# A change to a kernel

A Trainium2 kernel in Tile for eight cores. Each change is traced through the code before it is run; then its result is given, and at the end why.

## The inputs

From the reference program:

~~~python
D_MODEL = 1024
BATCH = 1
SEQ = 512
DEPTH = 2
MIX_WIDTH = D_MODEL
GM_GROUPS = 4
GM_DIM = MIX_WIDTH // 2 // GM_GROUPS
GM_W = GM_GROUPS * GM_DIM
GM_CHUNK = 128
ML_HEADS = 4
ML_DIM = MIX_WIDTH // 2 // ML_HEADS
ML_W = ML_HEADS * ML_DIM
ML_CHUNK = 128
CONV_WIDTH = 4
EV_IN = 2 * GM_W + 4 * ML_W + 2 * ML_HEADS
MLA_HEADS = 8
QK_NOPE = 128
QK_ROPE = 64
V_DIM = 128
Q_LORA = 512
KV_LORA = 256
ROPE_THETA = 10000.0
Q_BLOCK = 128
OD_IN = Q_LORA + KV_LORA + QK_ROPE
PEER_HEADS = 8
N_KEYS = 128
N_EXPERTS = N_KEYS * N_KEYS
PEER_TOPK = 16
PEER_QDIM = 256
PEER_HALF = PEER_QDIM // 2
PEER_BLOCK = 512
EPS = 1e-6
kernel_name = "hybrid_sgu_mlstm_mla_peer_trunk"
~~~

The reference program's inputs, by name, type and shape, before any split over the cores:

~~~text
x: bfloat16 [1, 512, 1024]
norm_mix: bfloat16 [2, 1024]
norm_ffn: bfloat16 [2, 1024]
norm_final: bfloat16 [1024]
ev_w_in: bfloat16 [1, 1024, 3080]
ev_gm_v_gain: bfloat16 [1, 512]
ev_gm_ws: bfloat16 [1, 4, 128, 128]
ev_gm_b: bfloat16 [1, 4, 128]
ev_conv_w: bfloat16 [1, 4, 1024]
ev_conv_b: bfloat16 [1, 1024]
ev_i_bias: bfloat16 [1, 4]
ev_f_bias: bfloat16 [1, 4]
ev_h_gain: bfloat16 [1, 512]
ev_w_out: bfloat16 [1, 1024, 1024]
od_w_in: bfloat16 [1, 1024, 832]
od_q_gain: bfloat16 [1, 512]
od_kv_gain: bfloat16 [1, 256]
od_w_uq: bfloat16 [1, 512, 1536]
od_w_ukv: bfloat16 [1, 256, 2048]
od_w_out: bfloat16 [1, 1024, 1024]
peer_w_q: bfloat16 [2, 1024, 2048]
peer_keys: bfloat16 [2, 8, 2, 128, 128]
peer_u: bfloat16 [2, 16384, 1024]
peer_v: bfloat16 [2, 16384, 1024]
~~~

## The kernel

This version passes the check below. Parts that the changes do not touch are left out, as marked.

~~~python
import numpy as np
import concourse.bass as bass
from concourse import mybir
AF = mybir.ActivationFunctionType
ALU = mybir.AluOpType
AX = mybir.AxisListType
F32 = mybir.dt.float32
BF16 = mybir.dt.bfloat16
F16 = mybir.dt.float16
U32 = mybir.dt.uint32
P = 128
S = 512
D = 1024
KT = 8
EPS = 1e-6
NEG = -1.0e30
GROUPS = [list(range(8))]
ALL8 = ("core_a", "core_b", "hbm")
HEAD4 = ("core_a", "core_b")
def input_shard_spec():
    return {
        "ev_gm_v_gain": (None, HEAD4),
# ... lines 23 to 32 left out
def _tables():
# ... lines 34 to 48 left out
    eye = np.eye(P, dtype=np.float32)
    trim = tri - 1.0
    dup = np.tile(np.eye(64, dtype=np.float32), (2, 2))
    return dict(cs=cs, tri=tri, trim=trim.astype(np.float32), caps=caps, eye=eye, dup=dup)
TAPS = None
KB = 1024
def kernel(tc, ins, outs):
    nc = tc.nc
    V, A, T, G = nc.vector, nc.scalar, nc.tensor, nc.gpsimd
    pid = nc.partition_id()
    half = pid % 2
    head = pid // 2
    tb = {k: nc.inline_tensor(v, name="tbl_" + k) for k, v in _tables().items()}
    def tap(name, ap):
        if TAPS is not None:
            d = nc.dram_tensor("tap_" + name, list(ap.shape), ap.dtype)
            nc.sync.dma_start(out=d[:], in_=ap)
            TAPS[name] = list(ap.shape)
    def load(out, in_, eng=None, slow=False):
        e = eng or nc.sync
        if slow:
            with nc.allow_non_contiguous_dma(reason="small strided load"):
                return e.dma_start(out=out, in_=in_)
        return e.dma_start(out=out, in_=in_)
    def after(inst, dep):
        tc.add_manual_dep(
            inst.ins, dep.ins.name, mybir.DependencyInfo(mybir.DependencyClass.Sync, mybir.DependencyReason.DATA),
            reason="keep bulk loads behind an exchange",
        )
    with (
        tc.tile_pool(name="const", bufs=1) as cp,
        tc.tile_pool(name="arena", bufs=1) as ap_,
        tc.tile_pool(name="psum", bufs=1, space=bass.MemoryType.PSUM) as pp,
    ):
        SIZES = {F32: 4, BF16: 2, F16: 2, U32: 4}
        class Region:
            def __init__(self, lo, hi):
                self.at, self.hi, self.n = int(lo * KB), int(hi * KB), 0
            def t(self, shape, dt, name):
                size = SIZES[dt]
                for d in shape[1:]:
                    size *= d
                off = self.at
                self.at += (size + 31) // 32 * 32
                assert self.at <= self.hi, (name, self.at, self.hi)
                return ap_.tile(shape, dt, name=name, offset=off)
            def ring(self, shape, dt, name, n):
                offs = []
                size = SIZES[dt]
                for d in shape[1:]:
                    size *= d
                for _ in range(n):
                    offs.append(self.at)
                    self.at += (size + 31) // 32 * 32
                assert self.at <= self.hi, (name, self.at, self.hi)
                count = [0]
                def new():
                    k = count[0]
                    count[0] += 1
                    return ap_.tile(shape, dt, name=f"{name}_{k}", offset=offs[k % n])
                return new
        A0, U0, V0, N0, W0, END = 0, 32, 64, 96, 104, 198
        def ps(shape, dt=F32, tag="mm", bufs=4):
            return pp.tile(shape, dt, tag=tag, bufs=bufs, name="ps_" + tag)
        def pt_(shape, dt=F32):
            return ps(shape, dt, tag="tp", bufs=2)
        def ph_(shape, dt=F32):
            return ps(shape, dt, tag="h", bufs=2)
        eye = cp.tile([P, P], F32, name="eye")
        load(eye[:], tb["eye"][:, :], eng=nc.scalar)
        tri = cp.tile([P, P], F32, name="tri")
        ones = cp.tile([P, P], F32, name="ones")
        G.memset(ones[:], 1.0)
        eyeb = cp.tile([P, P], BF16, name="eyeb")
        V.tensor_copy(eyeb[:], eye[:])
        eye16 = cp.tile([P, P], F16, name="eye16")
        V.tensor_copy(eye16[:], eye[:])
        itab = cp.tile([P, P, 8], F16, name="itab")
        G.iota(itab[:], [[1, P], [0, 8]], base=0, channel_multiplier=0, allow_small_or_imprecise_dtypes=True)
        rtab = cp.tile([P, 16, 64], F16, name="rtab")
        G.iota(rtab[:], [[1, 16], [0, 64]], base=0, channel_multiplier=0, allow_small_or_imprecise_dtypes=True)
        epst = cp.tile([P, 1], F32, name="epst")
        V.memset(epst[:], EPS)
        xT = cp.tile([P, KT, 64], F32, name="xT")
        sm = cp.tile([P, 60], F32, name="smallf")
        dum = cp.tile([P, 2], F32, name="dum")
        def gain(i):
            return sm[:, i * 8 : i * 8 + 8]
        def rstd_from(out, ssq, n):
            A.activation(out, ssq, AF.Sqrt, bias=epst[: ssq.shape[0], :], scale=1.0 / n)
            return V.reciprocal(out, out)
        def heat(n):
            pj = ph_([P, S])
            for _ in range(n):
                T.matmul(pj[:], eye16[:], itab[:, 0:64, :].rearrange("p a b -> p (a b)"), start=True, stop=True)
        def warm(func, dep_ap):
            A.activation(dum[0 : dep_ap.shape[0], 0:1], dep_ap, func, bias=epst[0 : dep_ap.shape[0], :], scale=0.0)
        class Norm:
            def __init__(self, R, name, cols, g):
                self.cols, self.g = cols, g
                self.w = cols.stop - cols.start
                self.sq = R.t([P, KT, self.w], F32, "sq" + name)
                self.xg = R.t([P, KT, self.w], F32, "xg" + name)
                self.rs = R.t([P, self.w], F32, "rs" + name)
                self.pq = None
                self.left = KT
            def piece(self, d0, n):
                if self.pq is None:
                    self.pq = pt_([P, self.w])
                d = slice(d0, d0 + n)
                xs = xT[:, d, self.cols]
                V.tensor_tensor(self.sq[:, d, :], xs, xs, op=ALU.mult)
                for j in range(d0, d0 + n):
                    T.matmul(self.pq[:], ones[:], self.sq[:, j, :], start=(self.left == KT), stop=(self.left == 1))
                    self.left -= 1
                V.tensor_tensor(
                    self.xg[:, d, :], xs, gain(self.g)[:, d].unsqueeze(2).broadcast_to([P, n, self.w]), op=ALU.mult
                )
            def done(self, out):
                rstd_from(self.rs[:], self.pq[:], D)
                V.tensor_tensor(out, self.xg[:], self.rs[:].unsqueeze(1).broadcast_to([P, KT, self.w]), op=ALU.mult)
        def halves(R, name, src, n):
            hi = R.t([P, n, 64], F16, name + "hi")
            lo = R.t([P, n, 64], F16, name + "lo")
            V.tensor_copy(hi[:], src)
            V.tensor_tensor(lo[:], src, hi[:], op=ALU.subtract)
            return hi, lo
        def exchange(out, in_, **kw):
            with tc.collective(replica_groups=GROUPS, shared_outs=[out], sems=1) as cc:
                send = cc.remote_dma_broadcast_einops(out, in_, remote_sem=cc.sems[0], **kw)
                return cc.wait_inc(cc.sems[0], send, acquire=[out])
        def out_proj(w, rhs, norm):
            todo = None
            for q in range(4):
                po = ph_([P, 2, 64])
                for e in range(2):
                    dt = q * 2 + e
                    for kk in range(8):
                        rs = rhs(kk)
                        for n, r in enumerate(rs):
                            T.matmul(
                                po[:, e, :], w[:, kk, dt * P : (dt + 1) * P], r,
                                start=(kk == 0 and n == 0), stop=(kk == 7 and n == len(rs) - 1),
                            )
                xs = xT[:, q * 2 : q * 2 + 2, :]
                V.tensor_tensor(xs, po[:], xs, op=ALU.add)
                if todo is not None:
                    norm.piece(todo, 2)
                todo = q * 2
            norm.piece(todo, 2)
        RN = Region(N0, W0)
# ... lines 200 to 202 left out
        def load_wq(l, wq):
            r = []
            for k in range(KT):
                for h in range(2):
                    r.append(load(wq[:, k, h * D : (h + 1) * D], ins["peer_w_q"][l, k * P : (k + 1) * P, h * D : (h + 1) * D]))
            return r
        def prep_keys(l):
            kn = kn_new()
            load(kn[:], ins["peer_keys"][l].rearrange("h p n d -> n (h p) d"))
            kT = kT_new()
            for g in range(2):
                pk = pt_([P, 8, P], BF16)
                for j in range(8):
                    T.transpose(pk[:, j, :], kn[:, g * 8 + j, :], eyeb[:])
                V.tensor_copy(kT[:, g * 8 : g * 8 + 8, :], pk[:])
            return kT
        def load_u(l, at):
            uT = ap_.tile([P, KT, 16 * P], BF16, name=f"uT{l}", offset=at * KB)
            ld = []
            for i in range(4):
                e = slice(i * 512, i * 512 + 512)
                ld.append(nc.sync.dma_start_transpose(out=uT[:, :, e], in_=ins["peer_u"][l, e, :]))
            return uT, ld
        def load_v(l):
            vs = vs_new()
            return vs, [load(vs[:, i, :], ins["peer_v"][l, i * P : (i + 1) * P, :]) for i in range(16)]
        got_g = []
        def peer(l, wq, kT, uT, norm, tail, queried, next_norm):
            gs = [ap_.tile([P, 8, 16, 16], F16, name=f"gs{l}_{c}", offset=(W0 + 4 * c) * KB) for c in range(4)]
            gr = [ap_.tile([P, 8, 16, 16], F16, name=f"gr{l}_{c}", offset=(W0 + 16 + 4 * c) * KB) for c in range(4)]
            hg = ap_.tile([P, 16, S], F16, name=f"hg{l}", offset=(W0 + 32) * KB)
            xall = ap_.tile([P, 8, KT, 64], F16, name=f"xall{l}", offset=(W0 + 48) * KB)
            R1 = Region(W0 + 56, W0 + 72)
            R2 = Region(W0 + 72, W0 + 88)
            xn = R1.t([P, KT, 64], F32, f"xnp{l}")
            norm.done(xn[:])
            hi, lo = halves(R1, f"xp{l}", xn[:], KT)
            arrived = exchange(xall[:], hi[:], repeat="R p k t -> S p R k t")
            vs = tail(l, arrived)
            warm(AF.Gelu_apprx_tanh, hi[:, 7, 0:1])
            qhl = R1.t([P, 16, 2, 64], BF16, f"qhl{l}")
            sc = R1.t([P, 4, 2, P], F32, f"sc{l}")
            sv = R2.t([P, 4, 2, 16], F32, f"sv{l}")
            si = R2.t([P, 4, 2, 16], U32, f"si{l}")
# ... lines 247 to 250 left out
            for hq in range(4):
                pq = ps([P, 4, 64])
                for j in range(4):
                    hp = hq * 4 + j
                    for n in range(2):
                        for k in range(KT):
                            T.matmul(
                                pq[:, j, :], wq[:, k, hp * P : (hp + 1) * P], (hi, lo)[n][:, k, :],
                                start=(k == 0 and n == 0), stop=(k == 7 and n == 1),
                            )
                if hq == 0:
                    heat(12)
                o = qhl[:, hq * 4 : hq * 4 + 4, :, :]
                A.copy(o[:, :, 0, :], pq[:])
                V.tensor_tensor(o[:, :, 1, :], pq[:], o[:, :, 0, :], op=ALU.subtract)
                pS = pt_([P, 2, P])
                for hh in range(2):
                    r = hh * 64
                    for p2 in range(2):
                        hp = (hq * 2 + hh) * 2 + p2
                        for n in range(2):
                            T.matmul(pS[r : r + 64, p2, :], qhl[:, hp, n, :], kT[:, hp, :], start=(n == 0), stop=(n == 1))
                A.copy(sc[:, hq, :, :], pS[:])
                for p2 in range(2):
                    s1 = sc[:, hq, p2, :]
                    wk = wk_new()
# ... lines 277 to 296 left out
                V.max(ts[:, hq, 8:16], wc[:, 0:112])
                V.max_index(tpos[:, hq, 0:8], ts[:, hq, 0:8], cd[:, hq, :])
                V.max_index(tpos[:, hq, 8:16], ts[:, hq, 8:16], wc[:, 0:112])
            queried(arrived)
            meta = R2.t([P, 3, 4, 16], F32, f"meta{l}")
# ... lines 302 to 354 left out
            RO = Region(W0 + 56, W0 + 72)
# ... lines 356 to 359 left out
                def bc(n):
                    return (
                        mT[:, n, c * 16 : c * 16 + 16].rearrange("p (a b) -> p a b", a=2).unsqueeze(2).broadcast_to([P, 2, P, 8])
                    )
# ... lines 364 to 385 left out
            for th in range(2):
                for i0, n in ((0, 8), (8, 4), (12, 4)):
                    for c in (2 * th, 2 * th + 1):
                        hv = hg[:, i0 : i0 + n, :].rearrange("p i (r t) -> p i r t", r=8)[:, :, :, c * 16 : c * 16 + 16]
                        V.tensor_tensor(hv, hv, gr[c][:, :, i0 : i0 + n, :].rearrange("p r i t -> p i r t"), op=ALU.mult)
                cols = slice(th * 32, th * 32 + 32)
                for d0, n in pieces_of[th]:
                    pd = ap_.tile([P, 8, n, 32], F16, name=f"pd{l}_{th}_{d0}", offset=int((W0 + 2 * th * 2 + d0 // 2) * KB))
                    pr = ap_.tile([P, 8, n, 32], F16, name=f"pr{l}_{th}_{d0}", offset=int((W0 + 48 + 4 * th + d0 // 2) * KB))
# ... lines 395 to 414 left out
        RNA = Region(W0 + 85, W0 + 89.5)
        norm_p0 = Norm(RNA, "p0", slice(0, 64), 2)
        R = Region(W0, W0 + 85)
        xf = ins["x"][0]
        xa = R.t([P, 4, D], BF16, "xa")
        xh = R.t([P, KT, S], BF16, "xh")
        xl = R.t([P, KT, S], BF16, "xl")
        w = R.t([P, KT, 776], BF16, "w_in0")
        wo = ap_.tile([P, 8, D], BF16, name="w_out0", offset=V0 * KB)
        rows = R.t([P, P], BF16, "rows")
# ... lines 425 to 429 left out
        vgain = R.t([P, P], BF16, "vgain")
        hgain = R.t([P, P], BF16, "hgain")
        trim = R.t([P, P], F32, "trim")
        for t in range(4):
            load(xa[:, t, :], xf[t * P : (t + 1) * P, :])
        load(rowm[:], ins["norm_mix"].rearrange("l (k p) -> (l k) p", p=P), eng=nc.scalar)
        wi = ins["ev_w_in"][0].rearrange("(k p) c -> p k c", p=P)
        UO, VGO, OO, VO, IO, QO, KO = 0, 128, 256, 384, 512, 520, 648
        def load_w(dst, src):
            load(w[:, :, dst : dst + P], wi[:, :, bass.ds(head * P + src, P)])
        load_w(VO, 2048)
        load(w[:, :, IO : IO + 8], wi[:, :, 3072:3080], slow=True)
        load_w(KO, 1536)
        V.memset(rows[0:64, :], 0.0)
        load(rows[30:34, :], ins["ev_conv_w"][0][:, bass.ds(head * P, P)])
        load(rows[34:38, :], ins["ev_conv_w"][0][:, bass.ds(head * P + 512, P)])
        load(rows[38:39, :], ins["ev_conv_b"][:, bass.ds(head * P, P)])
# ... lines 447 to 457 left out
        for dst, src in ((UO, 0), (VGO, 512), (OO, 2560)):
# ... lines 459 to 465 left out
        for k in range(8):
            load(wo[:, k, :], ins["ev_w_out"][0, k * P : (k + 1) * P, :])
        uT0, _ = load_u(0, U0)
        wq0 = ap_.tile([P, KT, 2048], BF16, name="wq0", offset=A0 * KB)
        load_wq(0, wq0)
        def own(sl, n=P):
            return bass.ds((half if sl == 0 else 3 - half) * n, n)
        send = R.t([P, 8, 2, 2, 64], BF16, "send0")
        recv = R.t([P, 8, 2, 2, 64], BF16, "recv0")
        G.memset(send[:], 0.0)
        zrow = R.t([1, S], F32, "zrow")
        G.memset(zrow[:], 0.0)
        prw = pt_([P, 16], BF16)
        T.transpose(prw[:], rowm[:], eyeb[0:16, 0:16])
        V.tensor_copy(sm[:, 0:16], prw[:])
        ssq = R.t([P, 4], F32, "ssq")
        jk = Region(V0 + 24, V0 + 32).ring([P, D], BF16, "junk", 4)
        for t in range(3):
            A.activation(jk()[:], xa[:, t, :], AF.Square, accum_out=ssq[:, t : t + 1])
        V.scalar_tensor_tensor(
            jk()[:], xa[:, 3, :], 1.0, xa[:, 3, :], op0=ALU.mult, op1=ALU.mult, accum_out=ssq[:, 3:4]
        )
        for k in range(KT):
            ptx = pt_([P, S], BF16)
            for t in range(4):
                T.transpose(ptx[:, t * P : (t + 1) * P], xa[:, t, k * P : (k + 1) * P], eyeb[:])
            A.activation(xh[:, k, :], ptx[:], AF.Copy, scale=sm[:, k : k + 1])
            V.scalar_tensor_tensor(xl[:, k, :], ptx[:], sm[:, k : k + 1], xh[:, k, :], op0=ALU.mult, op1=ALU.subtract)
        rst = R.t([P, 4], F32, "rst")
        rstd_from(rst[:], ssq[:], D)
        warm(AF.Softplus, rst[:, 0:1])
        rso = R.t([P, 2], F32, "rso")
        rsh = R.t([P, 2], F32, "rsh")
        for sl in range(2):
            V.tensor_copy(rso[:, sl : sl + 1], rst[:, own(sl, 1)])
        V.tensor_scalar(rsh[:], rso[:], 0.5, None, op0=ALU.mult)
        va = R.t([P, 4, 129], F32, "va")
        gi = R.t([P, 4, 2], F32, "gi")
        gi_b = R.t([P, 2], F32, "gib")
        V.memset(va[:, :, 128:129], 1.0)
        pvs = [ps([P, 136]) for _ in range(4)]
        for k in range(KT):
            for t in range(4):
                for n, xx in enumerate((xh, xl)):
                    T.matmul(
                        pvs[t][:], xx[:, k, t * P : (t + 1) * P], w[:, k, VO : VO + 136],
                        start=(k == 0 and n == 0), stop=(k == 7 and n == 1),
                    )
        V.tensor_copy(gi_b[:], smb[:])
# ... lines 515 to 519 left out
        for t in range(4):
            A.activation(va[:, t, 0:P], pvs[t][:, 0:P], AF.Copy, scale=rst[:, t : t + 1])
        li = gi[:, :, 0]
        sp = R.t([P, 4], F32, "sp")
        A.activation(sp[:], gi[:, :, 1], AF.Softplus, scale=-1.0)
        warm(AF.Gelu_apprx_tanh, sp[:, 0:1])
        incl = R.t([P, 4], F32, "incl")
        V.tensor_tensor_scan(incl[:], ones[:, 0:4], sp[:], 0.0, op0=ALU.mult, op1=ALU.add)
        pF = ph_([P, 4])
        T.matmul(pF[:], trim[:], sp[:], start=True, stop=False)
        T.matmul(pF[:], ones[:], incl[:], start=False, stop=True)
        Fn = R.t([P, 4], F32, "Fn")
        V.tensor_copy(Fn[:], pF[:])
        gc = R.t([P, 4], F32, "gc")
        V.tensor_tensor(gc[:], li, Fn[:], op=ALU.add)
        pr = ph_([1, S])
        for t in range(4):
            T.matmul(pr[:, t * P : (t + 1) * P], gc[:, t : t + 1], eye[:], start=True, stop=True)
        Mr = R.t([1, S], F32, "Mrow")
        V.tensor_tensor_scan(Mr[:], pr[:], zrow[:], 0.0, op0=ALU.max, op1=ALU.max)
        pM = ph_([P, 260])
        for sl in range(2):
            T.matmul(pM[:, sl * P : (sl + 1) * P], ones[0:1, :], Mr[:, own(sl)], start=True, stop=True)
        for t in range(4):
            T.matmul(pM[:, 256 + t : 257 + t], Mr[:, t * P : (t + 1) * P], ones[0:1, 0:1], start=True, stop=True)
        Mb = R.t([P, 260], F32, "Mb")
        V.tensor_copy(Mb[:], pM[:])
        em = R.t([P, 4], F32, "em")
        V.tensor_tensor(em[:], Fn[:], Mb[:, 256:260], op=ALU.subtract)
        prw = pt_([P, 64], BF16)
        T.transpose(prw[:], rows[0:64, :], eyeb[0:64, 0:64])
        V.tensor_copy(sm[:, 16:57], prw[:, 0:41])
        rB = R.t([P, S], F32, "rB")
        prb = ph_([P, S])
        dg_new = R.ring([P, P], F32, "dg", 2)
        for t in range(4):
            dg = dg_new()
            V.tensor_scalar(dg[:], eye[:], rst[:, t : t + 1], None, op0=ALU.mult)
            T.matmul(prb[:, t * P : (t + 1) * P], ones[:], dg[:], start=True, stop=True)
        A.copy(rB[:], prb[:])
        def project(off):
            pq = ps([P, S])
            for k in range(KT):
                for n, xx in enumerate((xh, xl)):
                    T.matmul(pq[:], w[:, k, off : off + P], xx[:, k, :], start=(k == 0 and n == 0), stop=(k == 7 and n == 1))
            return pq
        def conv_silu(out, z, wd, c0, n, tag):
            nb = z.shape[1]
            cv = R.t([P, nb, wd], F32, "cv" + tag)
            th = R.t([P, nb, wd], F32, "th" + tag)
            A.activation(cv[:], z[:, :, 0:wd], AF.Identity, scale=sm[:, c0 : c0 + 1], bias=sm[:, 54 + n : 55 + n])
            for j in range(1, 4):
                V.scalar_tensor_tensor(cv[:], z[:, :, j : j + wd], sm[:, c0 + j : c0 + j + 1], cv[:], op0=ALU.mult, op1=ALU.add)
            A.activation(th[:], cv[:], AF.Tanh, scale=0.5)
            V.scalar_tensor_tensor(out, th[:], 1.0, cv[:], op0=ALU.add, op1=ALU.mult)
        k2 = R.t([P, 1, S], F16, "k2")
        zk = R.t([P, 1, S + 4], F32, "zk")
        V.memset(zk[:, :, 0:3], 0.0)
        zq = R.t([P, S + 4], F32, "zq")
        V.memset(zq[:, 0:3], 0.0)
        pk = project(KO)
        V.tensor_tensor(zk[:, 0, 3 : 3 + S], pk[:], rB[:], op=ALU.mult)
        conv_silu(k2[:], zk[:, :, 0 : 3 + S], S, 50, 1, "k")
        pq = project(QO)
        V.tensor_tensor(zq[:, 3 : 3 + S], pq[:], rB[:], op=ALU.mult)
        zo = R.t([P, 2, 131], F32, "zo")
        for sl in range(2):
            V.tensor_copy(zo[:, sl, :], zq[:, bass.ds((half if sl == 0 else 3 - half) * P, 131)])
        q2 = R.t([P, 2, P], F16, "q2")
        conv_silu(q2[:], zo[:], P, 46, 0, "q")
        uvo = []
        for sl in range(2):
            pu = ps([P, 384])
            for k in range(KT):
                for n, xx in enumerate((xh, xl)):
                    T.matmul(pu[:], xx[:, k, own(sl)], w[:, k, 0:384], start=(k == 0 and n == 0), stop=(k == 7 and n == 1))
            ug = R.t([P, 256], F32, f"ug{sl}")
            A.activation(ug[:], pu[:, 0:256], AF.Gelu_apprx_tanh, scale=rso[:, sl : sl + 1])
            og = R.t([P, P], F32, f"og{sl}")
            A.activation(og[:], pu[:, 256:384], AF.Tanh, scale=rsh[:, sl : sl + 1])
            V.tensor_scalar(og[:], og[:], 1.0, 0.5, op0=ALU.add, op1=ALU.mult)
            V.tensor_tensor(og[:], og[:], hgain[:], op=ALU.mult)
            uvo.append((ug, og))
        A.activation(em[:], em[:], AF.Exp)
        smt = []
        co = 0
        for s in range(4):
            c0, wd = (0, 256) if s < 2 else (P, P)
            ar = R.t([P, wd], F32, f"ar{s}")
            V.tensor_scalar(ar[:], Mb[:, c0 : c0 + wd], -1.0, gc[:, s : s + 1], op0=ALU.mult, op1=ALU.add)
            V.tensor_tensor(ar[:], ar[:], caps[:, co : co + wd], op=ALU.min)
            A.activation(ar[:], ar[:], AF.Exp)
            smt.append((ar, c0))
            co += wd
        warm(AF.Sqrt, smt[3][0][:, 0:1])
        for s in range(4):
# ... lines 616 to 625 left out
        hl0 = R.t([P, 4, 2, 2, 64], BF16, "hl0")
        def place(sl, n, src):
            pT = pt_([P, P])
            T.transpose(pT[:], src, eye[:])
            vw = pT[:].rearrange("p (s t) -> p s t", s=4)
            ranks = bass.ds(4 * half if sl == 0 else 4 - 4 * half, 4)
            cols = slice(sl * 32, sl * 32 + 32)
            A.copy(send[:, ranks, n, 0, cols], vw)
            V.tensor_tensor(send[:, ranks, n, 1, cols], vw, send[:, ranks, n, 0, cols], op=ALU.subtract)
        R = Region(V0 + 16, V0 + 24)
# ... lines 636 to 638 left out
        for sl in range(2):
# ... lines 640 to 644 left out
        for sl in range(2):
# ... lines 646 to 655 left out
        hq = R.t([P, 2, P], F32, "hsq")
        for sl in range(2):
# ... lines 658 to 668 left out
        for sl in range(2):
# ... lines 670 to 676 left out
        exchange(recv[:], send[:], rearrange="R p S n l t -> S p R n l t")
        heat(14)
        rv = recv[:].rearrange("p (h o) n l t -> p o h (n l) t", o=2)
        hm = hl0[:].rearrange("p h n l t -> p h (n l) t")
        A.copy(hm[:, :, :, 0:32].unsqueeze(1), rv[:, bass.ds(pid // 4, 1), :, :, 0:32])
# ... lines 682 to 684 left out
        kT0 = prep_keys(0)
        RA = Region(U0, V0)
# ... lines 687 to 689 left out
        def tail(l):
            def loads(l_, arrived):
                vs, ld = load_v(l)
                for i in ld:
                    after(i, arrived)
                return vs
            return loads
        next_u = []
        def queried0(arrived):
            uT, ld = load_u(1, A0)
            for i in ld:
                after(i, arrived)
            next_u.append(uT)
        RNB = Region(W0 + 89.5, W0 + 94)
        norm_m1 = [Norm(RNB, f"m1{h}", slice(h * 32, h * 32 + 32), 1) for h in range(2)]
        peer(0, wq0, kT0, uT0, norm_p0, tail(0), queried0, norm_m1)
        uT1 = next_u[0]
        tap("x2", xT[:])
        norm_p1 = Norm(Region(W0 + 85, W0 + 89.5), "p1", slice(0, 64), 3)
        wi = ins["od_w_in"][0].rearrange("(k p) c -> p k c", p=P)
        ld = []
# ... lines 711 to 722 left out
        R = Region(W0 + 32, W0 + 85)
# ... lines 724 to 737 left out
        xn = R.t([P, KT, 64], F32, "xnm1")
        for h in range(2):
            norm_m1[h].done(xn[:, :, h * 32 : h * 32 + 32])
        xhi, xlo = halves(R, "xm1", xn[:], KT)
        pc = ps([P, 7, 64])
        for c in (4, 5, 0, 1, 2, 3, 6):
            for n in range(2):
                for k in range(KT):
                    T.matmul(pc[:, c, :], w1[:, k, c * P : (c + 1) * P], (xhi, xlo)[n][:, k, :], start=(k == 0 and n == 0), stop=(k == 7 and n == 1))
        heat(8)
        snd = R.t([P, 7, 64], F16, "snd1")
# ... lines 749 to 755 left out
        rc2 = R.t([P, 2, 64], F32, "rc2")
        for a, lo, n in ((0, 0, 4), (1, 4, 2)):
            for j in range(n):
                T.matmul(pcs[:, a, :], mean[:, a, :], csq[:, lo + j, :], start=(j == 0), stop=(j == n - 1))
        A.activation(rc2[:], pcs[:], AF.Sqrt, bias=epst[:])
        warm(AF.Exp, rc2[:, 1, 0:1])
        V.reciprocal(rc2[:], rc2[:])
        pkr = pt_([P, 64])
        T.matmul(pkr[:], dup[:], kr[:], start=True, stop=True)
        A.copy(snd[:, 6, :], pkr[:])
        for a, lo, n in ((0, 0, 4), (1, 4, 2)):
# ... lines 767 to 771 left out
        wq1 = ap_.tile([P, KT, 2048], BF16, name="wq1", offset=W0 * KB)
        for i in load_wq(1, wq1):
            after(i, arrived1)
        def nat(c):
            return rc[:, :, c, :].rearrange("p r (h t) -> p h r t", h=2)
        heat(16)
        sc = float(192.0**-0.5)
        qn = R.t([P, S], F16, "qn")
        qr = R.t([P, S], F16, "qr")
        kn = R.t([P, S], F16, "knT")
# ... lines 782 to 786 left out
        pq = ps([P, S])
# ... lines 788 to 809 left out
        for t in range(4):
# ... lines 811 to 833 left out
            )
        warm(AF.Sqrt, so[:, 7, 32:33])
        exchange(ro[:], so[:], rearrange="R p S t -> S p R t")
        heat(12)
        out_proj(wo1, lambda kk: [ro[:, kk, :]], norm_p1)
        tap("x3", xT[:])
        kT1 = prep_keys(1)
        norm_f = [Norm(Region(W0 + 89.5 + 2.25 * h, W0 + 91.75 + 2.25 * h), f"f{h}", slice(h * 32, h * 32 + 32), 4) for h in range(2)]
        peer(1, wq1, kT1, uT1, norm_p1, tail(1), lambda arrived: None, norm_f)
        tap("x4", xT[:])
        R = Region(W0 + 56, W0 + 72)
# ... lines 845 to 861 left out
~~~

## The check

Each version is built for the chip and then run in the instruction-level simulator with its race detector on. The run must end, and the outputs must be finite and agree with the reference within bounds. A version can fail by a data race, a semaphore race, a deadlock, NaN or inf, wrong values, a read of memory that it has not written, or a refusal by the build. The simulator fills memory that was never written with NaN and refuses most reads of bytes that still belong to an earlier tile. Tile gives a tile its slot at its first write; tiles of one tag take their slots in the order in which the code first writes them, while other ready work may be reordered; a deadlock over slots is found when the kernel is built.

## Change 1, to the kernel above

~~~diff
--- before.py
+++ after.py
@@ -164,15 +164,13 @@
                 V.tensor_tensor(
                     self.xg[:, d, :], xs, gain(self.g)[:, d].unsqueeze(2).broadcast_to([P, n, self.w]), op=ALU.mult
                 )
-            def done(self, out):
+            def done(self, out, lo=None):
                 rstd_from(self.rs[:], self.pq[:], D)
-                V.tensor_tensor(out, self.xg[:], self.rs[:].unsqueeze(1).broadcast_to([P, KT, self.w]), op=ALU.mult)
-        def halves(R, name, src, n):
-            hi = R.t([P, n, 64], F16, name + "hi")
-            lo = R.t([P, n, 64], F16, name + "lo")
-            V.tensor_copy(hi[:], src)
-            V.tensor_tensor(lo[:], src, hi[:], op=ALU.subtract)
-            return hi, lo
+                r = self.rs[:].unsqueeze(1).broadcast_to([P, KT, self.w])
+                V.tensor_tensor(out, self.xg[:], r, op=ALU.mult)
+                if lo is not None:
+                    V.tensor_tensor(self.xg[:], self.xg[:], r, op=ALU.mult)
+                    V.tensor_tensor(lo, self.xg[:], out, op=ALU.subtract)
         def exchange(out, in_, **kw):
             with tc.collective(replica_groups=GROUPS, shared_outs=[out], sems=1) as cc:
                 send = cc.remote_dma_broadcast_einops(out, in_, remote_sem=cc.sems[0], **kw)
@@ -202,13 +200,15 @@
         vs_new = Region(V0, N0).ring([P, 16, D], BF16, "vs", 1)
         def load_wq(l, wq):
             r = []
-            for k in range(KT):
-                for h in range(2):
+            for h in range(2):
+                for k in range(KT):
                     r.append(load(wq[:, k, h * D : (h + 1) * D], ins["peer_w_q"][l, k * P : (k + 1) * P, h * D : (h + 1) * D]))
             return r
-        def prep_keys(l):
+        def load_keys(l):
             kn = kn_new()
             load(kn[:], ins["peer_keys"][l].rearrange("h p n d -> n (h p) d"))
+            return kn
+        def prep_keys(kn):
             kT = kT_new()
             for g in range(2):
                 pk = pt_([P, 8, P], BF16)
@@ -234,13 +234,12 @@
             xall = ap_.tile([P, 8, KT, 64], F16, name=f"xall{l}", offset=(W0 + 48) * KB)
             R1 = Region(W0 + 56, W0 + 72)
             R2 = Region(W0 + 72, W0 + 88)
-            xn = R1.t([P, KT, 64], F32, f"xnp{l}")
-            norm.done(xn[:])
-            hi, lo = halves(R1, f"xp{l}", xn[:], KT)
+            hi = R1.t([P, KT, 64], F16, f"xp{l}")
+            norm.done(hi[:])
             arrived = exchange(xall[:], hi[:], repeat="R p k t -> S p R k t")
-            vs = tail(l, arrived)
+            tail(arrived)
             warm(AF.Gelu_apprx_tanh, hi[:, 7, 0:1])
-            qhl = R1.t([P, 16, 2, 64], BF16, f"qhl{l}")
+            qh = R1.t([P, 16, 64], F16, f"qh{l}")
             sc = R1.t([P, 4, 2, P], F32, f"sc{l}")
             sv = R2.t([P, 4, 2, 16], F32, f"sv{l}")
             si = R2.t([P, 4, 2, 16], U32, f"si{l}")
@@ -252,24 +251,15 @@
                 pq = ps([P, 4, 64])
                 for j in range(4):
                     hp = hq * 4 + j
-                    for n in range(2):
-                        for k in range(KT):
-                            T.matmul(
-                                pq[:, j, :], wq[:, k, hp * P : (hp + 1) * P], (hi, lo)[n][:, k, :],
-                                start=(k == 0 and n == 0), stop=(k == 7 and n == 1),
-                            )
-                if hq == 0:
-                    heat(12)
-                o = qhl[:, hq * 4 : hq * 4 + 4, :, :]
-                A.copy(o[:, :, 0, :], pq[:])
-                V.tensor_tensor(o[:, :, 1, :], pq[:], o[:, :, 0, :], op=ALU.subtract)
+                    for k in range(KT):
+                        T.matmul(pq[:, j, :], wq[:, k, hp * P : (hp + 1) * P], hi[:, k, :], start=(k == 0), stop=(k == 7))
+                A.copy(qh[:, hq * 4 : hq * 4 + 4, :], pq[:])
                 pS = pt_([P, 2, P])
                 for hh in range(2):
                     r = hh * 64
                     for p2 in range(2):
                         hp = (hq * 2 + hh) * 2 + p2
-                        for n in range(2):
-                            T.matmul(pS[r : r + 64, p2, :], qhl[:, hp, n, :], kT[:, hp, :], start=(n == 0), stop=(n == 1))
+                        T.matmul(pS[r : r + 64, p2, :], qh[:, hp, :], kT[:, hp, :], start=True, stop=True)
                 A.copy(sc[:, hq, :, :], pS[:])
                 for p2 in range(2):
                     s1 = sc[:, hq, p2, :]
@@ -297,7 +287,7 @@
                 V.max(ts[:, hq, 8:16], wc[:, 0:112])
                 V.max_index(tpos[:, hq, 0:8], ts[:, hq, 0:8], cd[:, hq, :])
                 V.max_index(tpos[:, hq, 8:16], ts[:, hq, 8:16], wc[:, 0:112])
-            queried(arrived)
+            vs = queried(arrived)
             meta = R2.t([P, 3, 4, 16], F32, f"meta{l}")
             ge = R2.t([P, 4, 16], F32, f"ge{l}")
             V.tensor_tensor(ge[:], ts[:], ts[:, :, 0:1].broadcast_to([P, 4, 16]), op=ALU.subtract)
@@ -383,11 +373,15 @@
                 A.activation(hg[:, i, :], ph[:], AF.Gelu_apprx_tanh)
             tap(f"mT{l}", mT[:])
             pieces_of = {0: ((0, 4), (4, 4)), 1: ((0, 4), (4, 2), (6, 2))}
+            prev = None
             for th in range(2):
                 for i0, n in ((0, 8), (8, 4), (12, 4)):
                     for c in (2 * th, 2 * th + 1):
                         hv = hg[:, i0 : i0 + n, :].rearrange("p i (r t) -> p i r t", r=8)[:, :, :, c * 16 : c * 16 + 16]
-                        V.tensor_tensor(hv, hv, gr[c][:, :, i0 : i0 + n, :].rearrange("p r i t -> p i r t"), op=ALU.mult)
+                        m = V.tensor_tensor(hv, hv, gr[c][:, :, i0 : i0 + n, :].rearrange("p r i t -> p i r t"), op=ALU.mult)
+                        if prev is not None:
+                            after(m, prev)
+                        prev = m
                 cols = slice(th * 32, th * 32 + 32)
                 for d0, n in pieces_of[th]:
                     pd = ap_.tile([P, 8, n, 32], F16, name=f"pd{l}_{th}_{d0}", offset=int((W0 + 2 * th * 2 + d0 // 2) * KB))
@@ -416,9 +410,11 @@
         norm_p0 = Norm(RNA, "p0", slice(0, 64), 2)
         R = Region(W0, W0 + 85)
         xf = ins["x"][0]
-        xa = R.t([P, 4, D], BF16, "xa")
-        xh = R.t([P, KT, S], BF16, "xh")
-        xl = R.t([P, KT, S], BF16, "xl")
+        RU = Region(U0, V0)
+        xa = RU.t([P, 4, D], BF16, "xa")
+        xb = RU.t([P, KT, S], BF16, "xb")
+        xh = R.t([P, KT, 4 + S], BF16, "xh")
+        xl = R.t([P, KT, 4 + S], BF16, "xl")
         w = R.t([P, KT, 776], BF16, "w_in0")
         wo = ap_.tile([P, 8, D], BF16, name="w_out0", offset=V0 * KB)
         rows = R.t([P, P], BF16, "rows")
@@ -430,15 +426,17 @@
         vgain = R.t([P, P], BF16, "vgain")
         hgain = R.t([P, P], BF16, "hgain")
         trim = R.t([P, P], F32, "trim")
-        for t in range(4):
-            load(xa[:, t, :], xf[t * P : (t + 1) * P, :])
         load(rowm[:], ins["norm_mix"].rearrange("l (k p) -> (l k) p", p=P), eng=nc.scalar)
+        for t in range(4):
+            nc.sync.dma_start_transpose(out=xb[:, :, t * P : (t + 1) * P], in_=xf[t * P : (t + 1) * P, :])
         wi = ins["ev_w_in"][0].rearrange("(k p) c -> p k c", p=P)
         UO, VGO, OO, VO, IO, QO, KO = 0, 128, 256, 384, 512, 520, 648
         def load_w(dst, src):
             load(w[:, :, dst : dst + P], wi[:, :, bass.ds(head * P + src, P)])
         load_w(VO, 2048)
         load(w[:, :, IO : IO + 8], wi[:, :, 3072:3080], slow=True)
+        for t in range(4):
+            load(xa[:, t, :], xf[t * P : (t + 1) * P, :], eng=nc.scalar)
         load_w(KO, 1536)
         V.memset(rows[0:64, :], 0.0)
         load(rows[30:34, :], ins["ev_conv_w"][0][:, bass.ds(head * P, P)])
@@ -465,11 +463,11 @@
         load(hgain[:], ins["ev_h_gain"][0].partition_broadcast(P))
         for k in range(8):
             load(wo[:, k, :], ins["ev_w_out"][0, k * P : (k + 1) * P, :])
-        uT0, _ = load_u(0, U0)
+        kn0 = load_keys(0)
         wq0 = ap_.tile([P, KT, 2048], BF16, name="wq0", offset=A0 * KB)
-        load_wq(0, wq0)
-        def own(sl, n=P):
-            return bass.ds((half if sl == 0 else 3 - half) * n, n)
+        ld_q0 = load_wq(0, wq0)
+        def own(sl, n=P, at=0, wd=None):
+            return bass.ds((half if sl == 0 else 3 - half) * n + at, wd or n)
         send = R.t([P, 8, 2, 2, 64], BF16, "send0")
         recv = R.t([P, 8, 2, 2, 64], BF16, "recv0")
         G.memset(send[:], 0.0)
@@ -478,19 +476,16 @@
         prw = pt_([P, 16], BF16)
         T.transpose(prw[:], rowm[:], eyeb[0:16, 0:16])
         V.tensor_copy(sm[:, 0:16], prw[:])
+        V.memset(xh[:, :, 0:4], 0.0)
+        G.memset(xl[:, :, 0:4], 0.0)
+        for k in range(KT):
+            V.tensor_scalar(xh[:, k, 4:], xb[:, k, :], sm[:, k : k + 1], None, op0=ALU.mult)
         ssq = R.t([P, 4], F32, "ssq")
         jk = Region(V0 + 24, V0 + 32).ring([P, D], BF16, "junk", 4)
-        for t in range(3):
+        for t in range(4):
             A.activation(jk()[:], xa[:, t, :], AF.Square, accum_out=ssq[:, t : t + 1])
-        V.scalar_tensor_tensor(
-            jk()[:], xa[:, 3, :], 1.0, xa[:, 3, :], op0=ALU.mult, op1=ALU.mult, accum_out=ssq[:, 3:4]
-        )
         for k in range(KT):
-            ptx = pt_([P, S], BF16)
-            for t in range(4):
-                T.transpose(ptx[:, t * P : (t + 1) * P], xa[:, t, k * P : (k + 1) * P], eyeb[:])
-            A.activation(xh[:, k, :], ptx[:], AF.Copy, scale=sm[:, k : k + 1])
-            V.scalar_tensor_tensor(xl[:, k, :], ptx[:], sm[:, k : k + 1], xh[:, k, :], op0=ALU.mult, op1=ALU.subtract)
+            V.scalar_tensor_tensor(xl[:, k, 4:], xb[:, k, :], sm[:, k : k + 1], xh[:, k, 4:], op0=ALU.mult, op1=ALU.subtract)
         rst = R.t([P, 4], F32, "rst")
         rstd_from(rst[:], ssq[:], D)
         warm(AF.Softplus, rst[:, 0:1])
@@ -504,65 +499,45 @@
         gi_b = R.t([P, 2], F32, "gib")
         V.memset(va[:, :, 128:129], 1.0)
         pvs = [ps([P, 136]) for _ in range(4)]
-        for k in range(KT):
-            for t in range(4):
-                for n, xx in enumerate((xh, xl)):
+        pk = ph_([P, S])
+        for n, xx in enumerate((xh, xl)):
+            for k in range(KT):
+                for t in range(4):
                     T.matmul(
-                        pvs[t][:], xx[:, k, t * P : (t + 1) * P], w[:, k, VO : VO + 136],
+                        pvs[t][:], xx[:, k, 4 + t * P : 4 + (t + 1) * P], w[:, k, VO : VO + 136],
                         start=(k == 0 and n == 0), stop=(k == 7 and n == 1),
                     )
+            if n == 0:
+                for k in range(KT):
+                    T.matmul(pk[:], w[:, k, KO : KO + P], xh[:, k, 4:], start=(k == 0), stop=False)
         V.tensor_copy(gi_b[:], smb[:])
         for t in range(4):
             gv = pvs[t][:, P : P + 8].rearrange("p (a b) -> p a b", a=2)[:, :, bass.ds(head, 1)]
             V.scalar_tensor_tensor(
                 gi[:, t, :].unsqueeze(2), gv, rst[:, t : t + 1], gi_b[:].unsqueeze(2), op0=ALU.mult, op1=ALU.add
             )
-        for t in range(4):
-            A.activation(va[:, t, 0:P], pvs[t][:, 0:P], AF.Copy, scale=rst[:, t : t + 1])
         li = gi[:, :, 0]
         sp = R.t([P, 4], F32, "sp")
         A.activation(sp[:], gi[:, :, 1], AF.Softplus, scale=-1.0)
-        warm(AF.Gelu_apprx_tanh, sp[:, 0:1])
+        warm(AF.Exp, sp[:, 0:1])
         incl = R.t([P, 4], F32, "incl")
         V.tensor_tensor_scan(incl[:], ones[:, 0:4], sp[:], 0.0, op0=ALU.mult, op1=ALU.add)
-        pF = ph_([P, 4])
-        T.matmul(pF[:], trim[:], sp[:], start=True, stop=False)
-        T.matmul(pF[:], ones[:], incl[:], start=False, stop=True)
-        Fn = R.t([P, 4], F32, "Fn")
-        V.tensor_copy(Fn[:], pF[:])
-        gc = R.t([P, 4], F32, "gc")
-        V.tensor_tensor(gc[:], li, Fn[:], op=ALU.add)
-        pr = ph_([1, S])
-        for t in range(4):
-            T.matmul(pr[:, t * P : (t + 1) * P], gc[:, t : t + 1], eye[:], start=True, stop=True)
-        Mr = R.t([1, S], F32, "Mrow")
-        V.tensor_tensor_scan(Mr[:], pr[:], zrow[:], 0.0, op0=ALU.max, op1=ALU.max)
-        pM = ph_([P, 260])
-        for sl in range(2):
-            T.matmul(pM[:, sl * P : (sl + 1) * P], ones[0:1, :], Mr[:, own(sl)], start=True, stop=True)
-        for t in range(4):
-            T.matmul(pM[:, 256 + t : 257 + t], Mr[:, t * P : (t + 1) * P], ones[0:1, 0:1], start=True, stop=True)
-        Mb = R.t([P, 260], F32, "Mb")
-        V.tensor_copy(Mb[:], pM[:])
-        em = R.t([P, 4], F32, "em")
-        V.tensor_tensor(em[:], Fn[:], Mb[:, 256:260], op=ALU.subtract)
+        for t in range(4):
+            A.activation(va[:, t, 0:P], pvs[t][:, 0:P], AF.Copy, scale=rst[:, t : t + 1])
+        rB = R.t([P, 4 + S], F32, "rB")
+        G.memset(rB[:, 0:4], 1.0)
+        prb = ph_([P, S])
+        dg_new = R.ring([P, P], F32, "dg", 4)
+        for t in range(4):
+            dg = dg_new()
+            G.tensor_scalar(dg[:], eye[:], rst[:, t : t + 1], None, op0=ALU.mult)
+            T.matmul(prb[:, t * P : (t + 1) * P], ones[:], dg[:], start=True, stop=True)
+        A.copy(rB[:, 4:], prb[:])
+        for k in range(KT):
+            T.matmul(pk[:], w[:, k, KO : KO + P], xl[:, k, 4:], start=False, stop=(k == 7))
         prw = pt_([P, 64], BF16)
         T.transpose(prw[:], rows[0:64, :], eyeb[0:64, 0:64])
         V.tensor_copy(sm[:, 16:57], prw[:, 0:41])
-        rB = R.t([P, S], F32, "rB")
-        prb = ph_([P, S])
-        dg_new = R.ring([P, P], F32, "dg", 2)
-        for t in range(4):
-            dg = dg_new()
-            V.tensor_scalar(dg[:], eye[:], rst[:, t : t + 1], None, op0=ALU.mult)
-            T.matmul(prb[:, t * P : (t + 1) * P], ones[:], dg[:], start=True, stop=True)
-        A.copy(rB[:], prb[:])
-        def project(off):
-            pq = ps([P, S])
-            for k in range(KT):
-                for n, xx in enumerate((xh, xl)):
-                    T.matmul(pq[:], w[:, k, off : off + P], xx[:, k, :], start=(k == 0 and n == 0), stop=(k == 7 and n == 1))
-            return pq
         def conv_silu(out, z, wd, c0, n, tag):
             nb = z.shape[1]
             cv = R.t([P, nb, wd], F32, "cv" + tag)
@@ -572,35 +547,32 @@
                 V.scalar_tensor_tensor(cv[:], z[:, :, j : j + wd], sm[:, c0 + j : c0 + j + 1], cv[:], op0=ALU.mult, op1=ALU.add)
             A.activation(th[:], cv[:], AF.Tanh, scale=0.5)
             V.scalar_tensor_tensor(out, th[:], 1.0, cv[:], op0=ALU.add, op1=ALU.mult)
+        pF = pt_([P, 4])
+        T.matmul(pF[:], trim[:], sp[:], start=True, stop=False)
+        T.matmul(pF[:], ones[:], incl[:], start=False, stop=True)
+        Fn = R.t([P, 4], F32, "Fn")
+        V.tensor_copy(Fn[:], pF[:])
+        gc = R.t([P, 4], F32, "gc")
+        V.tensor_tensor(gc[:], li, Fn[:], op=ALU.add)
+        pr = pt_([1, S])
+        for t in range(4):
+            T.matmul(pr[:, t * P : (t + 1) * P], gc[:, t : t + 1], eye[:], start=True, stop=True)
+        Mr = R.t([1, S], F32, "Mrow")
+        V.tensor_tensor_scan(Mr[:], pr[:], zrow[:], 0.0, op0=ALU.max, op1=ALU.max)
         k2 = R.t([P, 1, S], F16, "k2")
         zk = R.t([P, 1, S + 4], F32, "zk")
         V.memset(zk[:, :, 0:3], 0.0)
-        zq = R.t([P, S + 4], F32, "zq")
-        V.memset(zq[:, 0:3], 0.0)
-        pk = project(KO)
-        V.tensor_tensor(zk[:, 0, 3 : 3 + S], pk[:], rB[:], op=ALU.mult)
-        conv_silu(k2[:], zk[:, :, 0 : 3 + S], S, 50, 1, "k")
-        pq = project(QO)
-        V.tensor_tensor(zq[:, 3 : 3 + S], pq[:], rB[:], op=ALU.mult)
-        zo = R.t([P, 2, 131], F32, "zo")
+        V.tensor_tensor(zk[:, 0, 3 : 3 + S], pk[:], rB[:, 4:], op=ALU.mult)
+        pM = pt_([P, 260])
         for sl in range(2):
-            V.tensor_copy(zo[:, sl, :], zq[:, bass.ds((half if sl == 0 else 3 - half) * P, 131)])
-        q2 = R.t([P, 2, P], F16, "q2")
-        conv_silu(q2[:], zo[:], P, 46, 0, "q")
-        uvo = []
-        for sl in range(2):
-            pu = ps([P, 384])
-            for k in range(KT):
-                for n, xx in enumerate((xh, xl)):
-                    T.matmul(pu[:], xx[:, k, own(sl)], w[:, k, 0:384], start=(k == 0 and n == 0), stop=(k == 7 and n == 1))
-            ug = R.t([P, 256], F32, f"ug{sl}")
-            A.activation(ug[:], pu[:, 0:256], AF.Gelu_apprx_tanh, scale=rso[:, sl : sl + 1])
-            og = R.t([P, P], F32, f"og{sl}")
-            A.activation(og[:], pu[:, 256:384], AF.Tanh, scale=rsh[:, sl : sl + 1])
-            V.tensor_scalar(og[:], og[:], 1.0, 0.5, op0=ALU.add, op1=ALU.mult)
-            V.tensor_tensor(og[:], og[:], hgain[:], op=ALU.mult)
-            uvo.append((ug, og))
-        A.activation(em[:], em[:], AF.Exp)
+            T.matmul(pM[:, sl * P : (sl + 1) * P], ones[0:1, :], Mr[:, own(sl)], start=True, stop=True)
+        for t in range(4):
+            T.matmul(pM[:, 256 + t : 257 + t], Mr[:, t * P : (t + 1) * P], ones[0:1, 0:1], start=True, stop=True)
+        Mb = R.t([P, 260], F32, "Mb")
+        V.tensor_copy(Mb[:], pM[:])
+        em = R.t([P, 4], F32, "em")
+        V.tensor_tensor(em[:], Fn[:], Mb[:, 256:260], op=ALU.subtract)
+        exps = [A.activation(em[:], em[:], AF.Exp)]
         smt = []
         co = 0
         for s in range(4):
@@ -608,10 +580,38 @@
             ar = R.t([P, wd], F32, f"ar{s}")
             V.tensor_scalar(ar[:], Mb[:, c0 : c0 + wd], -1.0, gc[:, s : s + 1], op0=ALU.mult, op1=ALU.add)
             V.tensor_tensor(ar[:], ar[:], caps[:, co : co + wd], op=ALU.min)
-            A.activation(ar[:], ar[:], AF.Exp)
+            exps.append(A.activation(ar[:], ar[:], AF.Exp))
             smt.append((ar, c0))
             co += wd
-        warm(AF.Sqrt, smt[3][0][:, 0:1])
+        zo = R.t([P, 2, 131], F32, "zo")
+        pq = ph_([P, 2, 131])
+        for sl in range(2):
+            for n, xx in enumerate((xh, xl)):
+                for k in range(KT):
+                    T.matmul(
+                        pq[:, sl, :], w[:, k, QO : QO + P], xx[:, k, own(sl, P, 1, 131)],
+                        start=(k == 0 and n == 0), stop=(k == 7 and n == 1),
+                    )
+            V.tensor_tensor(zo[:, sl, :], pq[:, sl, :], rB[:, own(sl, P, 1, 131)], op=ALU.mult)
+        conv_silu(k2[:], zk[:, :, 0 : 3 + S], S, 50, 1, "k")
+        q2 = R.t([P, 2, P], F16, "q2")
+        conv_silu(q2[:], zo[:], P, 46, 0, "q")
+        uvo = []
+        for sl in range(2):
+            pu = ps([P, 384])
+            for n, xx in enumerate((xh, xl)):
+                for k in range(KT):
+                    T.matmul(pu[:], xx[:, k, own(sl, P, 4)], w[:, k, 0:384], start=(k == 0 and n == 0), stop=(k == 7 and n == 1))
+            ug = R.t([P, 256], F32, f"ug{sl}")
+            g_ = A.activation(ug[:], pu[:, 0:256], AF.Gelu_apprx_tanh, scale=rso[:, sl : sl + 1])
+            for e in exps:
+                after(g_, e)
+            og = R.t([P, P], F32, f"og{sl}")
+            A.activation(og[:], pu[:, 256:384], AF.Tanh, scale=rsh[:, sl : sl + 1])
+            V.tensor_scalar(og[:], og[:], 1.0, 0.5, op0=ALU.add, op1=ALU.mult)
+            G.tensor_tensor(og[:], og[:], hgain[:], op=ALU.mult)
+            uvo.append((ug, og))
+        warm(AF.Sqrt, uvo[1][0][:, 0:1])
         for s in range(4):
             ar, c0 = smt[s]
             pk = ps([P, 256 - c0])
@@ -674,36 +674,42 @@
         for k in range(KT):
             T.transpose(pxo[:, k, :], xo[:, k * P : (k + 1) * P], eyeb[0:64, 0:64])
         V.tensor_copy(xT[:], pxo[:])
-        exchange(recv[:], send[:], rearrange="R p S n l t -> S p R n l t")
-        heat(14)
+        kT0 = prep_keys(kn0)
+        arrived0 = exchange(recv[:], send[:], rearrange="R p S n l t -> S p R n l t")
+        for i in ld_q0[8:]:
+            after(i, arrived0)
         rv = recv[:].rearrange("p (h o) n l t -> p o h (n l) t", o=2)
         hm = hl0[:].rearrange("p h n l t -> p h (n l) t")
         A.copy(hm[:, :, :, 0:32].unsqueeze(1), rv[:, bass.ds(pid // 4, 1), :, :, 0:32])
         V.tensor_copy(hm[:, :, :, 32:64].unsqueeze(1), rv[:, bass.ds(1 - pid // 4, 1), :, :, 32:64])
         out_proj(wo, lambda kk: [hl0[:, kk % 4, kk // 4, n, :] for n in range(2)], norm_p0)
         tap("x1", xT[:])
-        kT0 = prep_keys(0)
         RA = Region(U0, V0)
         w1 = RA.t([P, KT, 896], BF16, "w_in1")
         uq = RA.t([P, 4, 256], BF16, "uq")
         wo1 = RA.t([P, 8, D], BF16, "w_out1")
-        def tail(l):
-            def loads(l_, arrived):
-                vs, ld = load_v(l)
-                for i in ld:
-                    after(i, arrived)
-                return vs
-            return loads
-        next_u = []
+        got_u = []
+        def behind(ld, dep):
+            for i in ld:
+                after(i, dep)
+        uT0, ld_u0 = load_u(0, U0)
+        def tail0(arrived):
+            behind(ld_u0, arrived)
         def queried0(arrived):
             uT, ld = load_u(1, A0)
-            for i in ld:
-                after(i, arrived)
-            next_u.append(uT)
+            behind(ld, arrived)
+            got_u.append(uT)
+            vs, ld = load_v(0)
+            behind(ld, arrived)
+            return vs
+        def queried1(arrived):
+            vs, ld = load_v(1)
+            behind(ld, arrived)
+            return vs
         RNB = Region(W0 + 89.5, W0 + 94)
         norm_m1 = [Norm(RNB, f"m1{h}", slice(h * 32, h * 32 + 32), 1) for h in range(2)]
-        peer(0, wq0, kT0, uT0, norm_p0, tail(0), queried0, norm_m1)
-        uT1 = next_u[0]
+        peer(0, wq0, kT0, uT0, norm_p0, tail0, queried0, norm_m1)
+        uT1 = got_u[0]
         tap("x2", xT[:])
         norm_p1 = Norm(Region(W0 + 85, W0 + 89.5), "p1", slice(0, 64), 3)
         wi = ins["od_w_in"][0].rearrange("(k p) c -> p k c", p=P)
@@ -735,16 +741,15 @@
         mean = R.t([P, 2, P], F32, "mean")
         G.memset(mean[:, 0, :], 1.0 / 512)
         G.memset(mean[:, 1, :], 1.0 / 256)
-        xn = R.t([P, KT, 64], F32, "xnm1")
+        xhi = R.t([P, KT, 64], F16, "xm1h")
+        xlo = R.t([P, KT, 64], F16, "xm1l")
         for h in range(2):
-            norm_m1[h].done(xn[:, :, h * 32 : h * 32 + 32])
-        xhi, xlo = halves(R, "xm1", xn[:], KT)
+            norm_m1[h].done(xhi[:, :, h * 32 : h * 32 + 32], xlo[:, :, h * 32 : h * 32 + 32])
         pc = ps([P, 7, 64])
         for c in (4, 5, 0, 1, 2, 3, 6):
             for n in range(2):
                 for k in range(KT):
                     T.matmul(pc[:, c, :], w1[:, k, c * P : (c + 1) * P], (xhi, xlo)[n][:, k, :], start=(k == 0 and n == 0), stop=(k == 7 and n == 1))
-        heat(8)
         snd = R.t([P, 7, 64], F16, "snd1")
         csq = R.t([P, 6, 64], F32, "csq")
         A.activation(csq[:], pc[:, 0:6, :], AF.Square)
@@ -758,8 +763,8 @@
             for j in range(n):
                 T.matmul(pcs[:, a, :], mean[:, a, :], csq[:, lo + j, :], start=(j == 0), stop=(j == n - 1))
         A.activation(rc2[:], pcs[:], AF.Sqrt, bias=epst[:])
+        V.reciprocal(rc2[:], rc2[:])
         warm(AF.Exp, rc2[:, 1, 0:1])
-        V.reciprocal(rc2[:], rc2[:])
         pkr = pt_([P, 64])
         T.matmul(pkr[:], dup[:], kr[:], start=True, stop=True)
         A.copy(snd[:, 6, :], pkr[:])
@@ -774,7 +779,6 @@
             after(i, arrived1)
         def nat(c):
             return rc[:, :, c, :].rearrange("p r (h t) -> p h r t", h=2)
-        heat(16)
         sc = float(192.0**-0.5)
         qn = R.t([P, S], F16, "qn")
         qr = R.t([P, S], F16, "qr")
@@ -833,13 +837,12 @@
                 po[:].rearrange("p (s t) -> p s t", s=4),
             )
         warm(AF.Sqrt, so[:, 7, 32:33])
+        kT1 = prep_keys(load_keys(1))
         exchange(ro[:], so[:], rearrange="R p S t -> S p R t")
-        heat(12)
         out_proj(wo1, lambda kk: [ro[:, kk, :]], norm_p1)
         tap("x3", xT[:])
-        kT1 = prep_keys(1)
         norm_f = [Norm(Region(W0 + 89.5 + 2.25 * h, W0 + 91.75 + 2.25 * h), f"f{h}", slice(h * 32, h * 32 + 32), 4) for h in range(2)]
-        peer(1, wq1, kT1, uT1, norm_p1, tail(1), lambda arrived: None, norm_f)
+        peer(1, wq1, kT1, uT1, norm_p1, lambda arrived: None, queried1, norm_f)
         tap("x4", xT[:])
         R = Region(W0 + 56, W0 + 72)
         od = outs[0][0].rearrange("(h r t) d -> h t r d", h=2, t=32)
~~~

### Trace

1. The hunks in order.
   - `Norm.done` gains `lo` and `halves` goes. `xg` is rewritten in place when `lo` is given.
   - `load_wq` becomes half-major. `prep_keys` is split into `load_keys` and `prep_keys(kn)`.
   - `peer`: one F16 `hi`, `qh` [P,16,64] F16, single-pass matmuls, no heat, and `vs` from `queried`. `after(m, prev)` chains the `hv` products.
   - Input: `xa` and `xb` move to U0. `xh` and `xl` are padded to 4+512. Four transposing DMAs fill `xb`, and `own` takes `at, wd`.
   - mLSTM gates: `pk` is accumulated early (tag h), `prb` and `pq` [P,2,131] are on h, and `pF`, `pr`, `pM` move to tp. `dg` is built on GpSimd, and `after(g_, e)` is added.
   - Exchange 0: `kT0` comes earlier and `ld_q0[8:]` goes behind `arrived0`. `uT0` is loaded later and put behind `arrived`.
   - Layer 1: `xhi`/`xlo` come from `done`, heats go, and keys load before the exchange.

2. Space. In `R`, `xa` gives back 4·1024·2 = 8192 bytes and `zq` gives back 516·4 = 2064. The pads add 2·8·4·2 = 128, `rB` 16 (padded to 32), and `dg` 2·512 = 1024. `R` shrinks. `RU` holds 8192 + 8192 bytes of its 32768. `R1` trades 2048+1024+1024+4096 for 1024+2048. In the layer-1 `R`, the F32 `xn` leaves and two F16 tiles of 1024 remain. All totals fall.

3. Does the padded index match the old convolution? The old `zq[b*128+i]` held position b·128+i−3. The new operand starts at `b*128+1` and the pad is 4, so element i is position b·128+i−3. For b=0 the first three columns are pads 1, 2, 3, which `V.memset(xh[:, :, 0:4], 0.0)` and `G.memset(xl[:, :, 0:4], 0.0)` write. `rB[:, 0:4]` is 1.0, so their product is 0. For b=3 the end is 385+131 = 516 = 4+512, exactly the width. The odd bf16 start is 2-byte aligned, which the Trainium skill's SBUF page allows. `own(sl, 1)` still gives width 1, and `own(sl, P, 4)` starts at position b·128.

4. Who writes `xb`? `dma_start_transpose(out=xb[:, :, t*P:(t+1)*P], in_=xf[...])` takes [128,1024] to [128,8,128], the form `load_u` uses with 512 rows. With t = 0, 1, 2 and 3 the columns 0–127, 128–255, 256–383 and 384–511 are covered. `xb[p,k,s]` is x[s, k·128+p], what the PE transposes produced. The dtype is 2 bytes, the destination is SBUF and the issuer is SP, as the DMA page requires.

5. PSUM tag h, two slots. `pk` takes one at its first xh matmul and `prb` the other. `pq` [P,2,131] needs a slot: `pk` is released after `zk`'s product, which needs `rB`, which needs `prb`. The remaining `pk` matmuls (xl) precede that product and need only `xl`. None waits for `pq`, so the chain ends.
   Tag tp: `prw`, `pF`, `pr`, `pM` are each evacuated by a V op whose inputs come earlier. Tag mm: four `pvs` are freed by the `gi` and `va` reads before `pu` needs a slot. No slot cycle appears.

6. Accumulation groups. `pk` opens with `start` at k=0 of xh and later resumes with `start=False` after `prb` and `pvs` matmuls. Those sit in other banks, since live tiles never share one, so its written-bits survive. In `pq`, `sl=0` runs 16 matmuls to `stop` before `sl=1` sends `start`; clearing bits does not clear data, and sl=0 is complete. In `pS`, each (r, p2) is now a single start/stop matmul, so nothing is accumulated across them.

7. Does `done` keep its values? With `lo`, `out` gets fp16(xg·r), then `xg` becomes xg·r in fp32, then `lo = xg − out`. That order preserves the read of the original `xg` by `out`. Element-for-element in-place multiplication has two tensor inputs, so no 2-port mode is involved. The two 32-column halves fill all 64 columns of `xhi` and `xlo`.

8. Engines. `G.tensor_scalar(dg[:], eye[:], rst...)` and `G.tensor_tensor(og[:], og[:], hgain[:])` have only SBUF operands. `prb` stays read by ACT, `pk` and `pq` by Vector. The four `dg` slots are each written before their matmul.

9. Precision. `hi` now alone forms queries: fp16 keeps 11 significant bits, and the query is stored as fp16 instead of a bf16 pair. Some near-tied keys can swap at rank 16. A swapped key at the tail has nearly the weight of the key it replaces. The weights and keys are bf16, coarser than the remaining operand. The expert path already sent fp16 `hi` through the exchange. An error beyond the bound is possible but is not shown.

10. Edges to later instructions. `ld_q0[8:]` is traced before `arrived0` and made to wait for it. With half-major order these are h=1, columns 1024–2047, used from hp=8 in `peer`. Nothing the exchange sends reads `wq0`, so there is no cycle. `kn0` loads before it and does not depend on it.

11. `uT0, ld_u0 = load_u(0, U0)` is traced before `peer(0)`, and `behind(ld_u0, arrived)` makes its four transposes wait for the exchange inside it. Can that exchange wait on those transposes? Its data input is `hi`, from `norm_p0`; its output is `xall` at W0+48. Neither overlaps U0. However, transposes are serialized against remote sends. If that order is fixed by trace position, the send waits for `ld_u0` and `ld_u0` for the arrival, a cycle. If it is fixed when instructions are ordered, the transposes follow the send and the wait is satisfied. The printed lines do not settle which. This stays open as the largest risk.

12. `uT0` bytes. U0 first holds `xa` and `xb`, read by the Square activations and the `xh`/`xl` products. Those readers are traced before `load_u(0, U0)`, so its writes follow the releases. `w1`, `uq` and `wo1` are loaded after `peer(0)`.

13. `vs` now comes from `queried`, traced after the scoring and before its use; V0's earlier `wo` is read in `out_proj` before. `queried0` and `queried1` both return it. `prep_keys(load_keys(1))` precedes the second exchange; the earlier `kT0` readers in `peer(0)` come before it, so the ring reuse is ordered. The ring definitions (lines 200–202) are left out.

14. Added order. `after(m, prev)` links each Vector product to the previous one, forward in trace. `after(g_, e)` links the Gelu to five earlier Exps, none of which reads `ug` or `pu`. Removing `heat` takes away only matmuls whose result nobody reads.

15. Weighing. Indices, slots, groups and operands hold. The riskiest new access is the shifted 131-column read, closed by the two pad memsets and the 516-column width. The remaining doubts are the backward edge on `ld_u0`, which no data dependence turns into a cycle, and then query precision. The forecast is a pass, with deadlock the likeliest alternative.

Verdict before the run: it passes the check (chance of passing: 62 in 100).

### Result

The version deadlocked.

~~~text
concourse.bass_interp.DeadlockException: Deadlock detected!
Tile oa0_0_1140 (needed by I-1143, InstTensorTensor from kernel.py::356) is waiting for a slot of tag 'offset=163840 bytes=4096 bufs=1 align_bytes=32' of pool 'arena' (bufs=1); live tiles on the bytes of that tag's free slots: xp0_811.
Tile ob0_2_1207 (needed by I-1208, InstTensorTensor from kernel.py::355) is waiting for a slot of tag 'offset=172032 bytes=4096 bufs=1 align_bytes=32' of pool 'arena' (bufs=1); all of that tag's slots are held by ob0_0_1141.
Tile ob0_3_1240 (needed by I-1241, InstTensorTensor from kernel.py::355) is waiting for a slot of tag 'offset=176128 bytes=4096 bufs=1 align_bytes=32' of pool 'arena' (bufs=1); all of that tag's slots are held by ob0_1_1174.
Tile oa0_3_1239 (needed by I-1242, InstTensorTensor from kernel.py::356) is waiting for a slot of tag 'offset=167936 bytes=4096 bufs=1 align_bytes=32' of pool 'arena' (bufs=1); all of that tag's slots are held by oa0_1_1173.
If the tiles on a line above must be live at the same time, raise bufs= for their tag or give some of them another tag.
If tiles on the same bytes must be live at the same time, give one of them other bytes, for example with offset= or a larger ring window.
Core 0, ins I-791, InstDmaTransposeAnt from kernel.py::224 deadlocked waiting for instruction I-818, InstRemoteWaitInc from kernel.py::177 to complete in instruction I-791
Core 0, ins I-792, InstDmaTransposeAnt from kernel.py::224 deadlocked waiting for instruction I-818, InstRemoteWaitInc from kernel.py::177 to complete in instruction I-792
Core 0, ins I-815, InstRemoteDMABroadcastHostgenTriggerAnt from kernel.py::175 deadlocked waiting for instruction I-792, InstDmaTransposeAnt from kernel.py::224 to start in instruction I-815
Core 0, ins I-815, InstRemoteDMABroadcastHostgenTriggerAnt from kernel.py::175 deadlocked waiting for instruction I-794, InstDmaTransposeAnt from kernel.py::224 to start in instruction I-815
[cut]
~~~

## Trying a fix

Step 11 found it: I-815 and I-818 are the opening and the arrival of peer 0's exchange. Transposes I-791 and I-792 from `load_u(0, U0)` wait for I-818, while I-815 waits for earlier-traced I-792 and I-794. `xp0_811` is the held source. The message is cut. Trace the load after the exchange.

~~~diff
--- before.py
+++ after.py
@@ -228,5 +228,5 @@
             return vs, [load(vs[:, i, :], ins["peer_v"][l, i * P : (i + 1) * P, :]) for i in range(16)]
         got_g = []
-        def peer(l, wq, kT, uT, norm, tail, queried, next_norm):
+        def peer(l, wq, kT, norm, tail, queried, next_norm):
             gs = [ap_.tile([P, 8, 16, 16], F16, name=f"gs{l}_{c}", offset=(W0 + 4 * c) * KB) for c in range(4)]
             gr = [ap_.tile([P, 8, 16, 16], F16, name=f"gr{l}_{c}", offset=(W0 + 16 + 4 * c) * KB) for c in range(4)]
@@ -238,5 +238,5 @@
             norm.done(hi[:])
             arrived = exchange(xall[:], hi[:], repeat="R p k t -> S p R k t")
-            tail(arrived)
+            uT = tail(arrived)
             warm(AF.Gelu_apprx_tanh, hi[:, 7, 0:1])
             qh = R1.t([P, 16, 64], F16, f"qh{l}")
@@ -693,7 +693,8 @@
             for i in ld:
                 after(i, dep)
-        uT0, ld_u0 = load_u(0, U0)
         def tail0(arrived):
-            behind(ld_u0, arrived)
+            uT, ld = load_u(0, U0)
+            behind(ld, arrived)
+            return uT
         def queried0(arrived):
             uT, ld = load_u(1, A0)
@@ -709,5 +710,5 @@
         RNB = Region(W0 + 89.5, W0 + 94)
         norm_m1 = [Norm(RNB, f"m1{h}", slice(h * 32, h * 32 + 32), 1) for h in range(2)]
-        peer(0, wq0, kT0, uT0, norm_p0, tail0, queried0, norm_m1)
+        peer(0, wq0, kT0, norm_p0, tail0, queried0, norm_m1)
         uT1 = got_u[0]
         tap("x2", xT[:])
@@ -843,5 +844,5 @@
         tap("x3", xT[:])
         norm_f = [Norm(Region(W0 + 89.5 + 2.25 * h, W0 + 91.75 + 2.25 * h), f"f{h}", slice(h * 32, h * 32 + 32), 4) for h in range(2)]
-        peer(1, wq1, kT1, uT1, norm_p1, lambda arrived: None, queried1, norm_f)
+        peer(1, wq1, kT1, norm_p1, lambda arrived: uT1, queried1, norm_f)
         tap("x4", xT[:])
         R = Region(W0 + 56, W0 + 72)
~~~

With the transposes traced after the send, both their serialization and the manual edge point forward, as for `load_u(1, A0)`, and `hi` can be released. No bytes move: U0's earlier readers and later `w1`, `uq`, `wo1` keep their order. `ld_q0[8:]` also has an edge to a later arrival, but those are plain loads that no send awaits. The fp16 query precision and left-out lines could still hide a fault; a pass is more likely. Chance of passing: 82 in 100.

The patched version passed the check.

The pass confirms that tracing `load_u(0, U0)` after the send removes the cycle; the patched version was not run on a chip. The patch cures the fault and gives up no part of the change: these transposes already had to wait for the arrival, and they still do. The backward edge of `ld_q0[8:]` stays and passes. Returning `uT` from `tail` in place of the `uT` parameter only carries the tile to its use.

## Why change 1 failed

The deciding rule is Tile's own: it serializes transposing DMAs against remote-DMA sends, in the order in which the code is traced, whether or not they share bytes. A manual dependency from an earlier-traced transpose to a later arrival runs against that order.

Before the change `load_u(0, U0)` also came early, but nothing tied it to an exchange, while `queried0` called `load_u(1, A0)` only after its exchange had been traced.

On a chip. The build stops while the instructions are being ordered, so no program exists and nothing reaches a chip.

The trace in hindsight. Step 11 described the very cycle, then left it open with "The printed lines do not settle which." Step 15 discounted it as "the backward edge on `ld_u0`, which no data dependence turns into a cycle", as if only an operand overlap could make the send wait.

Step 11 had already granted the serialization. Tile records its dependencies instruction by instruction as the code is traced, which settles the direction. `queried0` showed the safe order, creating its transposes after `arrived`.

Step 10's edge from `ld_q0[8:]` is also backward, but those are plain loads, and the patched version keeps it. A smaller slip is in step 2: `zq` gives back 2080 bytes after rounding to 32, not 2064. The doubt on precision in step 9 is not borne out: the patched version forms its queries in the same way and passes.

To carry over. When a manual dependency makes a transposing DMA wait for an exchange, check that the transpose is traced after that exchange's send. Tile's serialization makes a later-traced send wait for an earlier transpose, so an edge back to the arrival closes a cycle even without shared buffers.
